# A change to a kernel

A Trainium2 kernel in raw Bass. Each change is traced through the code before it is run; then its result is given, and at the end why.

## The inputs

From the reference program:

~~~python
D_MODEL = 1024
BATCH = 1
SEQ = 512
DEPTH = 1
RMS_EPS = 1e-6
N_MOD = 6
POOL_WINDOWS = (2, 4, 8, 16)
POOL_WIDTH = D_MODEL // 2
POOL_GROUP = POOL_WIDTH // len(POOL_WINDOWS)
MLA_HEADS = 8
QK_NOPE = D_MODEL // 16
QK_ROPE = D_MODEL // 32
V_HEAD = D_MODEL // 16
Q_LORA = D_MODEL // 4
KV_LORA = D_MODEL // 8
ROPE_THETA = 10000.0
Q_BLOCK = 128
MLA_WIDTH = MLA_HEADS * V_HEAD
IN_WIDTH = POOL_WIDTH + Q_LORA + KV_LORA + QK_ROPE + 2 * D_MODEL
PEER_HEADS = 8
PEER_KEYS = 128
PEER_EXPERTS = PEER_KEYS * PEER_KEYS
PEER_QUERY = 256
PEER_TOPK = 16
PEER_CHUNK = 128
kernel_name = "hybrid_pool_mla_peer_block"
_drawn_inputs = setup_inputs
def setup_inputs(seed: int = 0) -> dict:
    key = jax.random.key(seed)
    ks = jax.random.split(key, 24)
    L, D = DEPTH, D_MODEL
    def nrm(k, shape, scale):
        return jax.random.normal(k, shape, jnp.float32) * scale
    def gain(k, shape):
        return 1.0 + nrm(k, shape, 0.01)
    return {
        "x": nrm(ks[0], (BATCH, SEQ, D), 1.0),
        "c": nrm(ks[1], (BATCH, D), 1.0),
        "w_ada": nrm(ks[2], (L, D, N_MOD * D), 0.5 * D ** -0.5),
        "b_ada": nrm(ks[3], (L, N_MOD * D), 0.01),
        "g_pre1": gain(ks[4], (L, D)),
        "g_post1": gain(ks[5], (L, D)),
        "w_in": nrm(ks[6], (L, D, IN_WIDTH), D ** -0.5),
        "w_pool_group": nrm(ks[7], (L, len(POOL_WINDOWS), POOL_GROUP, POOL_GROUP), POOL_GROUP ** -0.5),
        "pool_scale": 1.0 + nrm(ks[8], (L, POOL_WIDTH), 0.1),
        "w_pool_o": nrm(ks[9], (L, POOL_WIDTH, D), POOL_WIDTH ** -0.5),
        "g_q_lat": gain(ks[10], (L, Q_LORA)),
        "w_q_up": nrm(ks[11], (L, Q_LORA, MLA_HEADS * (QK_NOPE + QK_ROPE)), Q_LORA ** -0.5),
        "g_kv_lat": gain(ks[12], (L, KV_LORA)),
        "w_kv_up": nrm(ks[13], (L, KV_LORA, MLA_HEADS * (QK_NOPE + V_HEAD)), KV_LORA ** -0.5),
        "w_mla_o": nrm(ks[14], (L, MLA_WIDTH, D), MLA_WIDTH ** -0.5),
        "w_out": nrm(ks[15], (L, D, D), D ** -0.5),
        "g_pre2": gain(ks[16], (L, D)),
        "g_post2": gain(ks[17], (L, D)),
        "w_query": nrm(ks[18], (L, D, PEER_HEADS * PEER_QUERY), D ** -0.5),
        "sub_keys1": nrm(ks[19], (L, PEER_HEADS, PEER_KEYS, PEER_QUERY // 2), (PEER_QUERY // 2) ** -0.5),
        "sub_keys2": nrm(ks[20], (L, PEER_HEADS, PEER_KEYS, PEER_QUERY // 2), (PEER_QUERY // 2) ** -0.5),
        "expert_u": nrm(ks[21], (L, PEER_EXPERTS, D), D ** -0.5),
        "expert_v": nrm(ks[22], (L, PEER_EXPERTS, D), 0.1),
    }
def setup_inputs(seed=0):
    import zlib
    import numpy as np
    out = dict(_drawn_inputs(seed))
    spreads = {}
    factors = {'g_pre1': 3.284, 'g_post1': 3.279, 'g_q_lat': 8.0, 'g_kv_lat': 6.67, 'g_post2': 8.0}
    for name, (base, spread) in spreads.items():
        noise = np.random.default_rng([zlib.crc32(name.encode()), seed]).standard_normal(out[name].shape)
        drawn = base * np.exp(spread * noise) if base else spread * noise
        out[name] = __import__('jax').numpy.asarray(drawn.astype(out[name].dtype))
    for name, factor in factors.items():
        out[name] = (out[name] * factor).astype(out[name].dtype)
    return out
~~~

## The kernel

This version passes the check below. Parts that the changes do not touch are left out, as marked.

~~~python
from contextlib import ExitStack
import concourse.bass as bass
from concourse import mybir
F32 = mybir.dt.float32
F32R = mybir.dt.float32r
BF16 = mybir.dt.bfloat16
U32 = mybir.dt.uint32
ALU = mybir.AluOpType
ACT = mybir.ActivationFunctionType
AX_X = mybir.AxisListType.X
P = 128
SEQ, D = 512, 1024
NT, ND = SEQ // P, D // P
HALF = 512
# ... lines 15 to 19 left out
SM_SCALE = float(QK) ** -0.5
EPS = 1e-6
RH, TOPK, KEYS = 8, 16, 128
# ... lines 23 to 43 stand in the diff
E_FIRST, E_BETWEEN, E_BESIDE, E_TAIL = 6, 4, TURNS // 2, 6
GOUT = 8
# ... lines 46 to 50 left out
def build(nc, x, c_col, b_ada, g_pre1, g_post1, g_pre2, g_post2, g_q, g_kv, wstream, w_q_up, w_kv_up,
# ... lines 52 to 58 left out
    with ctx:
        def sem(name):
            return ctx.enter_context(nc.semaphore(name))
        def at(name, kb, shape, dt=F32):
            return nc.alloc_sbuf_tensor_at(name, shape, dt, offset=base + int(kb * 1024))
        bank = [ctx.enter_context(nc.psum_tensor(f"bank{i}", [P, HALF], F32)) for i in range(8)]
        h = at("h", 0, [P, NT, D])
        mod = at("mod", 16, [P, 6, D])
        ident = at("ident", 40, [P, P])
        iota = at("iota", 40.5, [P, P])
        stat = at("stat", 41, [P, 96])
        SS1, SSL, SSZ, SSH, SSY = 0, 8, 16, 24, 32
        ones = at("ones", 41.5, [P, P])
# ... lines 72 to 75 left out
        xh = at("xh", 42, [P, ND, SEQ], F32R)
        xl = at("xl", 58, [P, ND, SEQ], F32R)
        ring = at("ring", 74, [P, RING, 4, HALF])
        w2 = at("w2", 98, [P, 2, 2, 4, HALF], F32R)
        QT = at("QT", 98, [QK, HEADS, SEQ])
        KT = at("KT", 114, [QK, HEADS, SEQ])
        ga = at("ga", 130, [P, 2, D])
# ... lines 83 to 88 left out
        csm = at("csm", 141, [P, 2, ND])
        nmax = at("nmax", 141.125, [P, UNITS])
# ... lines 91 to 96 stand in the diff
        wkvu = at("wkvu", 162.5, [P, HEADS * (NOPE + VH)])
        wqu = at("wqu", 166.5, [P, 2, HEADS * QK])
        latT = at("latT", 172.5, [P, 3, SEQ])
        xrow = at("xrow", 178.5, [P, 2, D])
# ... lines 101 to 131 left out
        v_part = at("v_part", 90, [P, 2, 2, 2, D], F32R)
        w_part = at("w_part", 122, [P, 2, 2, 2, SEQ], F32R)
        yacc = at("yacc", 138, [P, NT, D])
        g_in = at("g_in", 154, [P, 2, 2, SEQ])
        w_full = at("w_full", 162, [P, 2, SEQ])
        act_in = at("act_in", 195, [P, 2, 2, SEQ])
# ... lines 138 to 145 stand in the diff
        s_pool_in = sem("pool_tables_loaded")
        s_key = sem("keys_loaded")
        s_ring = [sem(f"block_loaded{i}") for i in range(RING)]
        s_half = sem("half_used")
        s_sig_c = sem("sigmoid_c")
        s_ada = sem("ada_block_used")
        s_adp = sem("ada_psum")
        s_mod = sem("mod_chunk")
        s_whi2 = sem("weight_high")
        s_wlo2 = sem("weight_low")
# ... lines 156 to 161 stand in the diff
        s_xp = sem("xpool_psum")
        s_xps = sem("xpool_ready")
# ... lines 164 to 202 left out
        s_xl = sem("x_low_ready")
# ... lines 204 to 236 left out
        s_chain = sem("dve_chain")
# ... lines 238 to 249 left out
            two(s_z, NT * (c + 1))
        for n in range(4):
# ... lines 252 to 258 stand in the diff
            engine.wait_ge(s_ptr, w + 1)
            if w >= 2:
# ... lines 261 to 263 left out
        block = ctx.enter_context(nc.Block())
# ... lines 265 to 277 stand in the diff
                    sp.dma_start(dst[:], src).then_inc(s_pool_in, 16)
                sp.dma_start(gq[:], g_q.to_broadcast([P, Q_LORA])).then_inc(s_tab, 16)
                sp.dma_start(gkv[:], g_kv.to_broadcast([P, KV_LORA])).then_inc(s_tab, 16)
# ... lines 281 to 283 left out
            for j, (kind, b) in enumerate(STREAM):
                if j >= RING:
                    k0, b0 = STREAM[j - RING]
                    sp.wait_ge(s_ada if k0 == "A" else s_wlo2, b0 + 1)
                sp.dma_start(ring[:, j % RING, :, :], wstream[j].rearrange("p (k n) -> p k n", k=4)
# ... lines 289 to 311 stand in the diff
            def early_pair(n, s):
# ... lines 313 to 379 left out
        def _(pool):
            nc.gpsimd.memset(ones[:], 1.0)
            nc.gpsimd.memset(mod[:, 0:2, :], 0.0).then_inc(s_zero, 1)
            def low_weight(b):
                pool.wait_ge(s_whi2, b + 1)
                nc.gpsimd.tensor_tensor(w2[:, b % 2, 1, :, :], ring[:, PLACE["W", b] % RING, :, :],
                                        w2[:, b % 2, 0, :, :].bitcast(F32), ALU.subtract).then_inc(s_wlo2, 1)
            for b in range(N_W):
                if b == W_MERGE:
                    pool.wait_ge(s_ktr, NT)
                    nc.gpsimd.memset(mod[:, 2:6, :], 0.0).then_inc(s_zero, 1)
                low_weight(b)
            def low_u(k, s, e):
                pool.wait_ge(s_uhi, k + 1)
                hi, lo = (u_part[:, e, r, :, :].rearrange("p k n -> p (k n)") for r in (0, 1))
                nc.gpsimd.tensor_tensor(lo, raw_u[:, s, e, :], hi.bitcast(F32), ALU.subtract).then_inc(s_ulo, 1)
            def low_v(j, s):
                for e in range(2):
                    pool.wait_ge(s_vhi, j * 2 + (e + 1))
                    nc.gpsimd.tensor_tensor(v_part[:, s, e, 1, :], raw_v[:, s, e, :],
                                            v_part[:, s, e, 0, :].bitcast(F32), ALU.subtract).then_inc(s_vlo, 1)
# ... lines 401 to 419 left out
        def _(act):
            a = nc.scalar
            act.wait_ge(s_c, 16)
            a.activation(csm[:, 1, :], csm[:, 0, :], ACT.Sigmoid).then_inc(s_sig_c, 1)
            def high_weight(b):
                j = PLACE["W", b]
                act.wait_ge(s_ring[j % RING], 16 * (j // RING + 1))
                if b >= 2:
                    act.wait_ge(*freed[b - 2])
                a.activation(w2[:, b % 2, 0, :, :], ring[:, j % RING, :, :], ACT.Copy).then_inc(s_whi2, 1)
            def high_x(i, n, b0=4):
                act.wait_ge(s_xtr, n)
                for b in range(2):
                    last = a.activation(xh[:, 4 * b:4 * b + 4, i * P:(i + 1) * P],
                                        bank[b0 + 2 * (i % 2) + b][:].rearrange("p (k t) -> p k t", k=4), ACT.Copy)
                last.then_inc(s_xT, 1)
            act.wait_ge(s_x, 16 * (NT + 1))
            for i in range(NT):
                last = a.activation(squares[:, i, :], h[:, i, :], ACT.Square, accum_out=stat[:, SS1 + i:SS1 + i + 1])
# ... lines 439 to 450 stand in the diff
                act.wait_ge(s_xp, i + 1)
                a.activation(xpool[:, i, :], bank[i][:], ACT.Copy).then_inc(s_xps, 1)
# ... lines 453 to 461 left out
            a.activation(stat[:, SSL:SSL + 2 * NT], stat[:, SSL:SSL + 2 * NT], ACT.Sqrt).then_inc(s_std, 1)
            for g in range(POOL_G):
                act.wait_ge(s_yp, g + 1)
                a.activation(ypT[:, 0, g, :], bank[2 + g % 2][:], ACT.Copy, scale=psc[:, g:g + 1]).then_inc(s_yph, 1)
            for i in range(NT):
                act.wait_ge(s_ltr, i + 1)
                a.activation(latT[:, :, i * P:(i + 1) * P],
                             bank[4 + i][:, 0:3 * P].rearrange("p (k t) -> p k t", k=3), ACT.Copy).then_inc(s_latT, 1)
            def q_rows(i):
# ... lines 471 to 473 left out
                for b in range(2):
                    last = a.activation(qs[:, i % 2, 4 * b:4 * b + 4, :],
                                        bank[b][:, 0:4 * QK].rearrange("p (h n) -> p h n", h=4), ACT.Copy,
                                        scale=SM_SCALE)
# ... lines 478 to 490 left out
            for u in range(STEPS):
# ... lines 492 to 501 left out
                if u >= HEADS + 3 and (u - HEADS - 3) % HEADS == 0:
                    i = (u - HEADS - 3) // HEADS
                    act.wait_ge(s_otr, i + 1)
                    a.activation(oT[:, 0, :, i * P:(i + 1) * P], bank[5][:].rearrange("p (k t) -> p k t", k=4),
                                 ACT.Copy).then_inc(s_oTh, 1)
# ... lines 507 to 511 left out
            for c in range(2):
# ... lines 513 to 521 left out
                high_weight(b)
# ... lines 523 to 529 stand in the diff
                    act.wait_ge(s_z, NT * c + i + 1)
                    a.activation(zz[:, i, c * HALF:(c + 1) * HALF], bank[4 * c + i][:], ACT.Copy).then_inc(s_zs, 1)
# ... lines 532 to 539 left out
            a.activation(stat[:, SSZ:SSZ + 4], stat[:, SSZ:SSZ + 4], ACT.Sqrt).then_inc(s_std, 1)
            high_weight(b + 1)
            b += 2
            for i in range(NT):
                act.wait_ge(s_h1, i + 1)
                last = a.activation(squares2[:, i, :], h[:, i, :], ACT.Square, accum_out=stat[:, SSH + i:SSH + i + 1])
            last.then_inc(s_sq, 1)
# ... lines 547 to 553 stand in the diff
                for m in range(4):
# ... lines 555 to 557 left out
                    a.activation(qT[:, m, :], bank[m][:], ACT.Copy).then_inc(s_qT, 1)
                if b < N_W:
# ... lines 560 to 562 left out
            def high_u(k, s, e, loads):
                act.wait_ge(s_ul[s], loads)
                a.activation(u_part[:, e, 0, :, :].rearrange("p k n -> p (k n)"), raw_u[:, s, e, :],
                             ACT.Copy).then_inc(s_uhi, 1)
# ... lines 567 to 577 left out
            def early_pairs(n0, count):
# ... lines 579 to 585 stand in the diff
                for e in range(2):
# ... lines 587 to 594 left out
            for i in range(NT):
# ... lines 596 to 599 left out
                with act.Fori(0, E_BESIDE // 2) as it:
                    for s in range(2):
                        for e in range(2):
# ... lines 603 to 605 left out
                            for q in range(QUADS):
                                act.wait_ge(s_gmm, it * (4 * QUADS) +
                                            (QUADS + (i * TURNS + turn) * QUADS + q + 1))
                                a.activation(gate_t[:, :, bass.ds(it * (16 * QUADS) + (turn * 4 * QUADS + 4 * q), 4)],
                                             bank[q][:].rearrange("p (t k) -> p k t", t=4),
                                             ACT.Copy).then_inc(s_gev, 1)
# ... lines 612 to 619 left out
            def high_v(j, s, loads):
                act.wait_ge(s_vl[s], loads)
                for e in range(2):
                    a.activation(v_part[:, s, e, 0, :], raw_v[:, s, e, :], ACT.Copy).then_inc(s_vhi, 1)
            def high_w(j, s, e):
                act.wait_ge(s_w, j * 2 + (e + 1))
                a.activation(w_part[:, s, e, 0, :], w_full[:, e, :], ACT.Copy).then_inc(s_whi, 1)
# ... lines 627 to 661 left out
            a.activation(stat[:, SSY:SSY + 4], stat[:, SSY:SSY + 4], ACT.Sqrt).then_inc(s_std, 1)
        @block.vector
        def _(dve):
            v = nc.vector
            count = [0]
            def link(ins):
# ... lines 668 to 674 stand in the diff
                                           1.0 / w, EPS, ALU.mult, ALU.add)
# ... lines 676 to 703 stand in the diff
                else:
                    last = v.tensor_copy(m, p)
                last.then_inc(s_mod, 1)
            def low_x(i, n, b0=4):
                dve.wait_ge(s_xT, n)
                for b in range(2):
                    k = slice(4 * b, 4 * b + 4)
                    last = v.tensor_tensor(xl[:, k, i * P:(i + 1) * P],
                                           bank[b0 + 2 * (i % 2) + b][:].rearrange("p (k t) -> p k t", k=4),
# ... lines 713 to 732 stand in the diff
            dve.wait_ge(s_tab, 16 * 8)
            def low_yp(g):
                dve.wait_ge(s_yph, g + 1)
                v.scalar_tensor_tensor(ypT[:, 1, g, :], bank[2 + g % 2][:], psc[:, g:g + 1],
                                       ypT[:, 0, g, :].bitcast(F32), ALU.mult, ALU.subtract).then_inc(s_ypT, 1)
# ... lines 738 to 746 left out
            for i in range(NT):
                scaled(lat[:, i, 0:Q_LORA], lat[:, i, 0:Q_LORA], stat[:, SSL + i:SSL + i + 1], gq[:])
                scaled(lat[:, i, Q_LORA:Q_LORA + KV_LORA], lat[:, i, Q_LORA:Q_LORA + KV_LORA],
                       stat[:, SSL + NT + i:SSL + NT + i + 1], gkv[:]).then_inc(s_ln, 1)
# ... lines 751 to 784 left out
            for i in range(NT):
# ... lines 786 to 792 stand in the diff
                    b = bank[SCORE_BANK[u % 3]]
                    diag = b[:, i * P:(i + 1) * P]
                    link(v.tensor_tensor(diag, diag, mask[:], ALU.add))
# ... lines 796 to 800 left out
                if u >= HEADS + 2 and (u - HEADS - 2) % HEADS == 0:
# ... lines 802 to 807 left out
                    v.tensor_tensor(osb[:], bank[4][:].rearrange("p (h n) -> p h n", h=HEADS),
                                    rinv[:, 8 * i:8 * i + 8].unsqueeze(2).to_broadcast([P, HEADS, VH]),
                                    ALU.mult).then_inc(s_o, 1)
                if u >= HEADS + 3 and (u - HEADS - 3) % HEADS == 0:
                    i = (u - HEADS - 3) // HEADS
# ... lines 813 to 822 stand in the diff
                    for i in range(NT):
# ... lines 824 to 826 left out
                        last = v.tensor_tensor(r, bank[4 * g + i][:], r, ALU.mult)
                        if g == 0:
                            last.then_inc(s_yad, 1)
                        else:
# ... lines 831 to 865 stand in the diff
                    for k in range(n):
                        last = v.max(vals(k)[:, lo:hi], src(k))
                    link(last)
                    for k in range(n):
                        last = v.max_index(idx(k)[:, lo:hi], vals(k)[:, lo:hi], src(k))
                    link(last)
# ... lines 872 to 891 left out
            for i in range(NT):
# ... lines 893 to 898 left out
                v.tensor_tensor(gexp[:, 0, :, :], best_v[:], best_v[:, :, 0:1].to_broadcast([P, RH, TOPK]),
                                ALU.subtract).then_inc(s_bv, 1)
# ... lines 901 to 912 left out
                v.tensor_tensor(picks[:, 2, :].rearrange("p (h k) -> p h k", h=RH), gexp[:, 1, :, :],
                                gsum[:, 1, :].unsqueeze(2).to_broadcast([P, RH, TOPK]), ALU.mult).then_inc(s_pk, 1)
# ... lines 915 to 917 left out
                with dve.Fori(0, E_BESIDE // 2) as it:
                    for turn in range(4):
                        for q in range(QUADS):
                            dve.wait_ge(s_gmm, it * (4 * QUADS) + ((i * TURNS + turn) * QUADS + q + 1))
                            for t in range(4):
                                def col(r):
# ... lines 924 to 929 left out
            def weigh(j, s, act_rows, loads, early_loads=None, add=None):
# ... lines 931 to 933 left out
                for e in range(2):
                    if early_loads is None:
                        dve.wait_ge(s_gelu, j * 2 + (2 * EARLY + e + 1))
                    v.tensor_tensor(w_full[:, e, :], act_rows[:, s, e, :], g_in[:, s, e, :], ALU.mult).then_inc(s_w, 1)
# ... lines 938 to 940 left out
                    v.tensor_tensor(w_part[:, s, e, 1, :], w_full[:, e, :], w_part[:, s, e, 0, :].bitcast(F32),
                                    ALU.subtract).then_inc(s_wlo, 1)
# ... lines 943 to 947 left out
            def adder(j):
                def add(r):
                    dve.wait_ge(s_y, j * YJ + (r + 1))
                    o = yacc[:, r // 2, (r % 2) * HALF:(r % 2 + 1) * HALF]
                    v.tensor_tensor(o, bank[r % YB][:], o, ALU.add).then_inc(s_yd, 1)
# ... lines 953 to 969 left out
            for i in range(NT):
                link(scaled(yacc[:, i, :], yacc[:, i, :], stat[:, SSY + i:SSY + i + 1], mod[:, GATE2, :]))
                v.tensor_tensor(h[:, i, :], h[:, i, :], yacc[:, i, :], ALU.add).then_inc(s_fin, 1)
        @block.tensor
        def _(pe):
            def matmul(o, l, r, first, last):
                return nc.tensor.matmul(o, l, r, start=bool(first), stop=bool(last))
            def split(b):
                pe.wait_ge(s_wlo2, b + 1)
# ... lines 979 to 989 stand in the diff
                return last
            def row_blocks(rows):
# ... lines 992 to 1001 stand in the diff
                    for i in range(NT):
                        for k in range(4):
                            for r, (xp, wp) in enumerate(PASSES):
                                last = matmul(bank[banks + i][:, 0:n],
                                              (xl if xp else xh)[:, 4 * kh + k, i * P:(i + 1) * P],
                                              w2[:, (b0 + kh) % 2, wp, k, 0:n], kh + k + r == 0,
                                              kh and k == 3 and r == 2)
                        if kh:
# ... lines 1010 to 1018 stand in the diff
            def pool(g):
# ... lines 1020 to 1078 left out
                    lift(i + 1)
                turn(i)
# ... lines 1081 to 1086 stand in the diff
                        pe.wait_ge(s_exp, u - 2)
                    matmul(bank[SCORE_BANK[u % 3]][:, 0:(i + 1) * P], QT[:, hd, i * P:(i + 1) * P],
# ... lines 1089 to 1117 left out
            for c in range(2):
                if c:
                    pe.wait_ge(s_yad, NT)
                project(W_MERGE + 6 * c, 0, s_gp)
                if c:
# ... lines 1123 to 1128 stand in the diff
                    split(b)
                    for i in range(NT):
                        pe.wait_ge(s_sg, 2 * NT * c + NT * g + i + 1)
                        for k in range(4):
                            for r, (xp, wp) in enumerate(PASSES):
                                last = matmul(bank[4 * g + i][:], src[:, xp, k, i * P:(i + 1) * P],
                                              w2[:, b % 2, wp, k, :], k + r == 0, k == 3 and r == 2)
                        last.then_inc(signal, 1)
# ... lines 1137 to 1162 stand in the diff
                    pe.wait_ge(s_qT, 4 * n + m + 1)
                    if n:
# ... lines 1165 to 1169 left out
            for n in range(4):
                for kh in range(KH):
# ... lines 1172 to 1183 left out
                    if not kh:
                        last.then_inc(s_half, 1)
# ... lines 1186 to 1203 left out
            for i in range(NT):
# ... lines 1205 to 1222 left out
                count = E_BETWEEN if i + 1 < NT else E_TAIL
# ... lines 1224 to 1226 left out
            def combine(j, s):
                pe.wait_ge(s_wlo, j * 2 + 2)
                pe.wait_ge(s_vlo, j * 2 + 2)
                for r in range(YJ):
# ... lines 1231 to 1233 left out
                    col = slice((r % 2) * HALF, (r % 2 + 1) * HALF)
# ... lines 1235 to 1254 left out
def kernel(**inputs):
# ... lines 1256 to 1260 left out
    def blocks(w, n_chunks=None):
        rows, cols = w.shape
        b = w.reshape(rows // HALF, 4, P, cols // HALF, HALF).transpose(3, 0, 2, 1, 4)
        return b.reshape(cols // HALF, rows // HALF, P, 4 * HALF)
    def stream():
        ada = blocks(a["w_ada"][0])
        w_in = a["w_in"][0]
        pool_w = blocks(w_in[:, 0:HALF])
        lat_w = np.zeros((D, HALF), w_in.dtype)
# ... lines 1270 to 1277 stand in the diff
        parts += list(blocks(a["w_out"][0])) + list(blocks(a["w_query"][0]))
        weights = np.concatenate(parts)
        return np.stack([(modulation if kind == "A" else weights)[i] for kind, i in STREAM])
    def tables():
        band = np.zeros((P, 3, POOL_G, P), f)
        for g, w in enumerate((2, 4, 8, 16)):
# ... lines 1284 to 1294 left out
        sin = np.concatenate([-sin, sin], 1).reshape(NT, P, ROPE).transpose(1, 0, 2)
        mask = np.where(np.arange(P)[None, :] <= np.arange(P)[:, None], f(0), f(-1e30)).astype(f)
        return band, cos, sin, mask
    band, cos, sin, mask = tables()
    k12 = np.concatenate([a["sub_keys1"][0], a["sub_keys2"][0]], axis=0)
    ins = [
# ... lines 1301 to 1307 stand in the diff
        ("w_kv_up", a["w_kv_up"][0]),
        ("w_group", a["w_pool_group"][0].transpose(1, 0, 2)),
        ("pool_scale", a["pool_scale"][0].reshape(POOL_G, P).T),
        ("keys", k12.transpose(2, 0, 1)),
        ("pool_band", band), ("rope_cos", cos), ("rope_sin", sin),
        ("ident", np.eye(P, dtype=f)), ("mask", mask),
# ... lines 1314 to 1319 left out
    for name, v in ins:
        v = np.ascontiguousarray(v)
        arrays[f"in_{name}"] = v
        args.append(nc.dram_tensor(f"in_{name}", v.shape, mybir.dt.from_np(v.dtype), kind="ExternalInput").ap())
    args.append(nc.dram_tensor("out_0", (SEQ, D), F32, kind="ExternalOutput").ap())
# ... lines 1325 to 1327 left out
~~~

## The check

Each version is built for the chip and then run in the instruction-level simulator with its race detector on. The run must end, and the outputs must be finite and agree with the reference within bounds. A version can fail by a data race, a semaphore race, a deadlock, NaN or inf, wrong values, a read of memory that it has not written, or a refusal by the build. The simulator fills memory that was never written with NaN and refuses most reads of bytes that still belong to an earlier tile. The race detector takes semaphore waits and drains, with what follows from them, as order. Queue order serves between TensorE's matmuls and transposes, except in the row-tile case below; on another engine it does not order a compute instruction's write after an earlier compute instruction's read, whatever the distance. It also counts as data races, when nothing orders them, two engines on one PSUM bank and 32-partition quadrant, reads included; two matmuls from different row tiles of one tiling mode into one bank and quadrant; and two Pool instructions in which different Q7 cores both read or both write the same 16 partitions, the cores being counted from each operand's start partition. A wait on an engine's compute instruction covers its earlier compute instructions. Most reads of SBUF or PSUM bytes last written under another tensor's name are refused, padding included.

## Change 1, to the kernel above

~~~diff
--- before.py
+++ after.py
@@ -23,21 +23,24 @@
 SIDES = 2 * RH
 NEG = -3.0e38
 KH = 2
-ADA_FIRST, ADA_REST = 4, 8
+ADA_FIRST, ADA_ATT, ADA_MERGE = 4, 4, 4
 W_IN = 0
 W_MERGE = W_IN + 2 * KH
 W_OUT = W_MERGE + 2 * 6
 W_QUERY = W_OUT + 2 * KH
 N_W = W_QUERY + 4 * KH
-N_A = KH * (ADA_FIRST + ADA_REST)
 RING = 3
-STREAM = [("A", i) for i in range(KH * ADA_FIRST)] + [("W", i) for i in range(W_MERGE)]
-for _t in range(KH * ADA_REST):
-    STREAM += [("W", W_MERGE + _t), ("A", KH * ADA_FIRST + _t)]
-STREAM += [("W", i) for i in range(W_QUERY, N_W)]
+STREAM = [("A", 0), ("A", 1), ("W", W_IN), ("A", 2), ("A", 3), ("A", 4), ("A", 5), ("A", 6), ("W", W_IN + 1), ("A", 7)]
+STREAM += [("W", i) for i in range(W_IN + KH, W_MERGE)]
+STREAM += [("A", KH * ADA_FIRST + i) for i in range(KH * ADA_ATT)]
+STREAM += [("W", W_MERGE), ("W", W_MERGE + 1)]
+for _t in range(KH * ADA_MERGE):
+    STREAM += [("A", KH * (ADA_FIRST + ADA_ATT) + _t), ("W", W_MERGE + 2 + _t)]
+STREAM += [("W", i) for i in range(W_MERGE + 2 + KH * ADA_MERGE, N_W)]
 PLACE = {block: j for j, block in enumerate(STREAM)}
 SHIFT1, SCALE1, GATE1, SHIFT2, SCALE2, GATE2 = range(6)
-ADA_ORDER = [SCALE1, SHIFT1, GATE1, SHIFT2, SCALE2, GATE2]
+CHUNKS = [(SCALE1, 0), (SHIFT1, 0), (SCALE1, 1), (SHIFT1, 1)]
+CHUNKS += [(vec, half) for vec in (GATE1, SHIFT2, SCALE2, GATE2) for half in range(2)]
 PAIRS = KEYS // 2
 QUADS = 4
 TURNS = P // (4 * QUADS)
@@ -91,6 +94,9 @@
         rsum = at("rsum", 141.25, [P, UNITS])
         rinv = at("rinv", 141.375, [P, UNITS])
         psc = at("psc", 141.5, [P, POOL_G])
+        gcol = at("gcol", 142, [P, ND])
+        mcol = at("mcol", 142.125, [P, 2, ND])
+        xT = at("xT", 186.5, [P, ND, SEQ])
         squares = at("squares", 146.5, [P, 4, D])
         ypT = at("ypT", 146.5, [P, 2, POOL_G, SEQ], F32R)
         oT = at("oT", 162.5, [P, 2, 4, SEQ], F32R)
@@ -138,8 +144,9 @@
         squares3 = at("squares3", 74, [P, 4, D])
         s_c = sem("c_loaded")
         s_x = sem("x_loaded")
+        s_gc = sem("gain_column_loaded")
         s_g1 = sem("gains1_loaded")
-        s_g2 = sem("gains2_loaded")
+        s_g2 = sem("gain2_loaded")
         s_zero = sem("modulation_zeroed")
         s_bias = sem("bias_loaded")
         s_tab = sem("tables_loaded")
@@ -156,6 +163,13 @@
         s_sq = sem("squares_summed")
         s_var = sem("variance")
         s_std = sem("std")
+        s_r1 = sem("rstd1")
+        s_xs = sem("x_scaled")
+        s_x1tr = sem("x_rows_transposed")
+        s_xraw = sem("xT_read")
+        s_xm = sem("xT_modulated")
+        s_x1h = sem("x1_high")
+        s_x1l = sem("x1_low")
         s_xn = sem("x_normed")
         s_xtr = sem("x_transposed")
         s_xT = sem("xT_ready")
@@ -252,7 +266,8 @@
             two(s_q, 4 * (n + 1))
         assert len(freed) == N_W
         SCORE_BANK = (0, 1, 6)
-        ADA_BANK = [0, 1, 2, 3, 4, 5, 6, 7, 0, 1, 2, 3]
+        ADA_BANK = [4] * ADA_FIRST + [7] * ADA_ATT + [4, 5, 6, 7]
+        ATT_ADA = 4 * KH + 2
         STEPS = UNITS + 6
         def read_prT(engine, copy, w):
             n = w // HEADS + 1
@@ -265,13 +280,14 @@
         @block.sync
         def _(sp):
             sp.dma_start(csm[:, 0, :], c_col).then_inc(s_c, 16)
+            sp.dma_start(ident[:], ident_in).then_inc(s_x, 16)
+            for i in range(NT):
+                sp.dma_start(h[:, i, :], x[i * P:(i + 1) * P, :]).then_inc(s_x, 16)
+            sp.wait_ge(s_zero, 1)
+            sp.dma_start(mod[0:1, 0:2, :], b_ada[0:2, :].unsqueeze(0)).then_inc(s_bias, 16)
             def early_tables():
-                for i in range(NT):
-                    sp.dma_start(h[:, i, :], x[i * P:(i + 1) * P, :]).then_inc(s_x, 16)
-                sp.dma_start(ident[:], ident_in).then_inc(s_x, 16)
-                sp.wait_ge(s_zero, 1)
-                sp.dma_start(mod[0:1, 0:2, :], b_ada[0:2, :].unsqueeze(0)).then_inc(s_bias, 16)
-                sp.dma_start(ga[:, 0, :], g_pre1.to_broadcast([P, D])).then_inc(s_g1, 16)
+                sp.dma_start(gcol[:], g_pre1).then_inc(s_gc, 16)
+                sp.dma_start(ga[:, 0, :], g_pre2.to_broadcast([P, D])).then_inc(s_g1, 16)
                 sp.dma_start(ga[:, 1, :], g_post1.to_broadcast([P, D])).then_inc(s_g1, 16)
             def tables():
                 for dst, src in ((band, pool_band), (wgr, w_group), (psc, pool_scale)):
@@ -289,23 +305,21 @@
                              ).then_inc(s_ring[j % RING], 16)
                 if j == RING - 1:
                     early_tables()
-                if (kind, b) == ("W", 1):
+                if (kind, b) == ("W", W_IN + KH):
                     tables()
-                if (kind, b) == ("W", W_MERGE):
+                if (kind, b) == ("A", KH * ADA_FIRST + RING - 1):
                     sp.wait_ge(s_zero, 2)
                     sp.dma_start(mod[0:1, 2:6, :], b_ada[2:6, :].unsqueeze(0)).then_inc(s_bias, 16)
-                    sp.wait_ge(s_mod, ADA_FIRST)
-                    sp.dma_start(ga[:, 0, :], g_pre2.to_broadcast([P, D])).then_inc(s_g2, 16)
-                if (kind, b) == ("W", W_QUERY):
+                if (kind, b) == ("W", W_MERGE + 2):
                     sp.wait_ge(s_mod, ADA_FIRST + 2)
                     sp.dma_start(ga[:, 1, :], g_post2.to_broadcast([P, D])).then_inc(s_g2, 16)
                 if (kind, b) == ("W", W_QUERY + 1):
-                    sp.wait_ge(s_mod, ADA_FIRST + ADA_REST)
+                    sp.wait_ge(s_mod, len(CHUNKS))
                     sp.dma_start(key_sb[:], keys).then_inc(s_key, 16)
             sp.wait_ge(s_h1, NT)
             sp.dma_start(h_scratch, h[:].rearrange("p i n -> p (i n)")).then_inc(s_hout, 16)
             sp.wait_ge(s_hout, 16)
-            sp.wait_ge(s_xn, 2 * NT)
+            sp.wait_ge(s_xn, NT)
             def load_u(n, s):
                 sp.dma_start(raw_u[:, s, :, :], expert_u[bass.ds(n, 1)].rearrange("o p e n -> (o p) e n")
                              ).then_inc(s_ul[s], 16)
@@ -439,12 +453,35 @@
             last.then_inc(s_sq, 1)
             act.wait_ge(s_var, 1)
             a.activation(stat[:, SS1:SS1 + 4], stat[:, SS1:SS1 + 4], ACT.Sqrt).then_inc(s_std, 1)
+            def scale_x(i):
+                if i >= 2:
+                    act.wait_ge(s_x1tr, i - 1)
+                a.activation(xrow[:, i % 2, :], h[:, i, :], ACT.Copy, scale=stat[:, SS1 + i:SS1 + i + 1]
+                             ).then_inc(s_xs, 1)
+            def read_xT(i):
+                act.wait_ge(s_x1tr, i + 1)
+                for b in range(2):
+                    last = a.activation(xT[:, 4 * b:4 * b + 4, i * P:(i + 1) * P],
+                                        bank[2 * i + b][:].rearrange("p (k t) -> p k t", k=4), ACT.Copy)
+                last.then_inc(s_xraw, 1)
+            def high_x1(d):
+                act.wait_ge(s_xm, d + 1)
+                a.activation(xh[:, d, :], xT[:, d, :], ACT.Copy).then_inc(s_x1h, 1)
+            act.wait_ge(s_r1, 1)
+            scale_x(0)
+            scale_x(1)
+            read_xT(0)
+            scale_x(2)
+            read_xT(1)
+            scale_x(3)
             high_weight(0)
-            high_x(0, 1)
-            high_x(1, 2)
+            read_xT(2)
+            read_xT(3)
+            for d in range(ND // 2):
+                high_x1(d)
             high_weight(1)
-            high_x(2, 3)
-            high_x(3, 4)
+            for d in range(ND // 2, ND):
+                high_x1(d)
             high_weight(2)
             act.wait_ge(s_pool_in, 48)
             for i in range(NT):
@@ -523,7 +560,7 @@
                 high_weight(b + 1)
                 b += 2
             for i in range(NT):
-                high_x(i, NT + i + 1, 0)
+                high_x(i, i + 1, 0)
             for c in range(2):
                 high_weight(b)
                 for i in range(NT):
@@ -547,7 +584,7 @@
             act.wait_ge(s_var, 4)
             a.activation(stat[:, SSH:SSH + 4], stat[:, SSH:SSH + 4], ACT.Sqrt).then_inc(s_std, 1)
             for i in range(NT):
-                high_x(i, 2 * NT + i + 1)
+                high_x(i, NT + i + 1)
             for n in range(4):
                 if b < N_W:
                     high_weight(b)
@@ -579,7 +616,7 @@
                 with act.Fori(0, count // 2) as it:
                     for s in range(2):
                         early_pair(it * 16, it * 2 + (n0 + s), s, n0)
-            act.wait_ge(s_xn, 2 * NT)
+            act.wait_ge(s_xn, NT)
             for e in range(2):
                 high_u(e, 0, e, 16)
             for n in range(2):
@@ -668,7 +705,7 @@
                 count[0] += 1
                 ins.then_inc(s_chain, 1)
                 dve.wait_ge(s_chain, count[0])
-            def rstd(col, n, width, stage):
+            def rstd(col, n, width, stage, signal=None):
                 dve.wait_ge(s_sq, stage)
                 for k, w in enumerate(width):
                     last = v.tensor_scalar(stat[:, col + n * k:col + n * (k + 1)], stat[:, col + n * k:col + n * (k + 1)],
@@ -676,28 +713,53 @@
                 last.then_inc(s_var, 1)
                 dve.wait_ge(s_std, stage)
                 m = n * len(width)
-                link(v.reciprocal(stat[:, col:col + m], stat[:, col:col + m]))
+                last = v.reciprocal(stat[:, col:col + m], stat[:, col:col + m])
+                if signal is None:
+                    link(last)
+                else:
+                    last.then_inc(signal, 1)
             def scaled(o, rows, r, g):
                 return v.scalar_tensor_tensor(o, rows, r, g, ALU.mult, ALU.mult)
             dve.wait_ge(s_sig_c, 1)
             link(v.tensor_tensor(csm[:, 1, :], csm[:, 0, :], csm[:, 1, :], ALU.mult))
+            before = []
+            def ada_piece(i, k):
+                q, kh = divmod(i, KH)
+                vec, half = CHUNKS[q]
+                j = PLACE["A", i]
+                m = mod[:, vec, half * HALF:(half + 1) * HALF]
+                if k == 0:
+                    dve.wait_ge(s_ring[j % RING], 16 * (j // RING + 1))
+                if before:
+                    dve.wait_ge(*before.pop())
+                last = v.scalar_tensor_tensor(m, ring[:, j % RING, k, :],
+                                              csm[:, 1, 4 * kh + k:4 * kh + k + 1], m, ALU.mult, ALU.add)
+                if k < 3:
+                    count[0] += 1
+                    last.then_inc(s_chain, 1)
+                    before.append((s_chain, count[0]))
+                else:
+                    last.then_inc(s_ada, 1)
+                    before.append((s_ada, i + 1))
             def ada_block(i):
-                q, kh = divmod(i, KH)
-                j = PLACE["A", i]
-                m = mod[:, ADA_ORDER[q // 2], (q % 2) * HALF:(q % 2 + 1) * HALF]
-                dve.wait_ge(s_ring[j % RING], 16 * (j // RING + 1))
                 for k in range(4):
-                    last = v.scalar_tensor_tensor(m, ring[:, j % RING, k, :],
-                                                  csm[:, 1, 4 * kh + k:4 * kh + k + 1], m, ALU.mult, ALU.add)
-                    if k < 3:
-                        link(last)
-                last.then_inc(s_ada, 1)
-                dve.wait_ge(s_ada, i + 1)
+                    ada_piece(i, k)
+            def ada_column(q):
+                dve.wait_ge(s_adp, q + 1)
+                vec, half = CHUNKS[q]
+                cols = slice(4 * half, 4 * half + 4)
+                p = bank[ADA_BANK[q]][:, 4 * q:4 * q + 4]
+                if vec == SCALE1:
+                    v.scalar_tensor_tensor(mcol[:, 0, cols], p, 1.0, gcol[:, cols], ALU.add, ALU.mult
+                                           ).then_inc(s_mod, 1)
+                else:
+                    v.tensor_copy(mcol[:, 1, cols], p).then_inc(s_mod, 1)
             def ada_back(q):
                 dve.wait_ge(s_adp, q + 1)
-                vec, cols = ADA_ORDER[q // 2], slice((q % 2) * HALF, (q % 2 + 1) * HALF)
+                vec, half = CHUNKS[q]
+                cols = slice(half * HALF, (half + 1) * HALF)
                 m, p = mod[:, vec, cols], bank[ADA_BANK[q]][:]
-                if vec in (SCALE1, SCALE2):
+                if vec == SCALE2:
                     last = v.scalar_tensor_tensor(m, p, 1.0, ga[:, 0, cols], ALU.add, ALU.mult)
                 elif vec in (GATE1, GATE2):
                     last = v.tensor_tensor(m, p, ga[:, 1, cols], ALU.mult)
@@ -713,20 +775,26 @@
                                            xh[:, k, i * P:(i + 1) * P].bitcast(F32), ALU.subtract)
                 last.then_inc(s_xl, 1)
             dve.wait_ge(s_bias, 16)
-            for i in range(KH * ADA_FIRST):
-                ada_block(i)
-            dve.wait_ge(s_g1, 32)
-            rstd(SS1, NT, [D], 1)
-            for q in range(ADA_FIRST):
-                ada_back(q)
-            dve.wait_ge(s_mod, ADA_FIRST)
-            for i in range(NT):
-                if i >= 2:
-                    low_x(i - 2, i - 1)
-                link(scaled(xrow[:, i % 2, :], h[:, i, :], stat[:, SS1 + i:SS1 + i + 1], mod[:, SCALE1, :]))
-                v.tensor_tensor(xrow[:, i % 2, :], xrow[:, i % 2, :], mod[:, SHIFT1, :], ALU.add).then_inc(s_xn, 1)
-            low_x(2, 3)
-            low_x(3, 4)
+            ada_block(0)
+            rstd(SS1, NT, [D], 1, s_r1)
+            for c in range(2):
+                for i in range(1 if c == 0 else 2 * KH, 2 * KH * (c + 1)):
+                    ada_block(i)
+                if c == 0:
+                    dve.wait_ge(s_gc, 16)
+                for q in range(2 * c, 2 * c + 2):
+                    ada_column(q)
+                dve.wait_ge(s_mod, 2 * c + 2)
+                dve.wait_ge(s_xraw, NT)
+                def low_x1(d):
+                    dve.wait_ge(s_x1h, d + 1)
+                    v.tensor_tensor(xl[:, d, :], xT[:, d, :], xh[:, d, :].bitcast(F32), ALU.subtract).then_inc(s_x1l, 1)
+                for d in range(4 * c, 4 * c + 4):
+                    v.tensor_scalar(xT[:, d, :], xT[:, d, :], mcol[:, 0, d:d + 1], mcol[:, 1, d:d + 1],
+                                    ALU.mult, ALU.add).then_inc(s_xm, 1)
+                    if d > 4 * c:
+                        low_x1(d - 1)
+                low_x1(4 * c + 3)
             for i in range(NT):
                 dve.wait_ge(s_lp, i + 1)
                 v.tensor_copy(lat[:, i, :], bank[4 + i][:, 0:LAT]).then_inc(s_lat, 1)
@@ -786,7 +854,13 @@
                 if i + 1 < NT:
                     kv_rows(i + 1)
                 read_KT(i)
+            dve.wait_ge(s_bias, 32)
+            dve.wait_ge(s_g1, 32)
             for u in range(STEPS):
+                if u < 4 * KH * ADA_ATT:
+                    ada_piece(KH * ADA_FIRST + u // 4, u % 4)
+                if u >= ATT_ADA + 2 and (u - ATT_ADA - 2) % (4 * KH) == 0:
+                    ada_back(ADA_FIRST + (u - ATT_ADA - 2) // (4 * KH))
                 if u < UNITS:
                     i = u // HEADS
                     dve.wait_ge(s_sc, u + 1)
@@ -813,10 +887,9 @@
                     dve.wait_ge(s_oTh, i + 1)
                     v.tensor_tensor(oT[:, 1, :, i * P:(i + 1) * P], bank[5][:].rearrange("p (k t) -> p k t", k=4),
                                     oT[:, 0, :, i * P:(i + 1) * P].bitcast(F32), ALU.subtract).then_inc(s_oT, 1)
-            dve.wait_ge(s_bias, 32)
-            a0 = KH * ADA_FIRST
+            a0 = KH * (ADA_FIRST + ADA_ATT)
             for c in range(2):
-                for _ in range(4):
+                for _ in range(4 - c):
                     ada_block(a0)
                     a0 += 1
                 for g, s in ((0, s_ya), (1, s_yb)):
@@ -831,35 +904,27 @@
                             link(last)
                             dve.wait_ge(s_yad, NT * c + i + 1)
                             v.tensor_tensor(sg[:, c, i, :], sg[:, c, i, :], r, ALU.add).then_inc(s_mg, 1)
-                    ada_block(a0)
-                    a0 += 1
-            for i in range(NT):
-                low_x(i, NT + i + 1, 0)
+                    if c == 0 and g == 0:
+                        ada_block(a0)
+                        a0 += 1
+            for i in range(NT):
+                low_x(i, i + 1, 0)
             dve.wait_ge(s_g2, 16)
-            for _ in range(4):
-                ada_block(a0)
-                a0 += 1
-            for q in range(ADA_FIRST, ADA_FIRST + 4):
+            for q in range(ADA_FIRST + ADA_ATT, len(CHUNKS)):
                 ada_back(q)
             rstd(SSZ, NT, [D], 3)
-            dve.wait_ge(s_mod, ADA_FIRST + 4)
+            dve.wait_ge(s_mod, len(CHUNKS))
             for i in range(NT):
                 link(scaled(zz[:, i, :], zz[:, i, :], stat[:, SSZ + i:SSZ + i + 1], mod[:, GATE1, :]))
                 v.tensor_tensor(h[:, i, :], h[:, i, :], zz[:, i, :], ALU.add).then_inc(s_h1, 1)
-            ada_back(ADA_FIRST + 4)
-            ada_back(ADA_FIRST + 5)
             dve.wait_ge(s_h1, NT)
             rstd(SSH, NT, [D], 4)
-            dve.wait_ge(s_mod, ADA_FIRST + 6)
             for i in range(NT):
                 link(scaled(zz[:, i, :], h[:, i, :], stat[:, SSH + i:SSH + i + 1], mod[:, SCALE2, :]))
                 v.tensor_tensor(zz[:, i, :], zz[:, i, :], mod[:, SHIFT2, :], ALU.add).then_inc(s_xn, 1)
                 if i >= 1:
-                    low_x(i - 1, 2 * NT + i)
-            low_x(NT - 1, 3 * NT)
-            dve.wait_ge(s_g2, 32)
-            ada_back(ADA_FIRST + 6)
-            ada_back(ADA_FIRST + 7)
+                    low_x(i - 1, NT + i)
+            low_x(NT - 1, 2 * NT)
             def top16(vals, idx, src, n):
                 for part in range(2):
                     lo, hi = 8 * part, 8 * part + 8
@@ -979,11 +1044,17 @@
             PASSES = ((0, 0), (0, 1), (1, 0))
             def ada_sum(q):
                 pe.wait_ge(s_ada, KH * (q + 1))
-                m = mod[:, ADA_ORDER[q // 2], (q % 2) * HALF:(q % 2 + 1) * HALF]
+                vec, half = CHUNKS[q]
+                m = mod[:, vec, half * HALF:(half + 1) * HALF]
                 matmul(bank[ADA_BANK[q]][:], ones[:], m, True, True).then_inc(s_adp, 1)
-            pe.wait_ge(s_zero, 1)
-            for q in range(ADA_FIRST):
-                ada_sum(q)
+            def ada_sum_columns(q):
+                pe.wait_ge(s_ada, KH * (q + 1))
+                vec, half = CHUNKS[q]
+                for k in range(4):
+                    col = half * HALF + k * P
+                    last = matmul(bank[ADA_BANK[q]][:, 4 * q + k:4 * q + k + 1], mod[:, vec, col:col + P],
+                                  ones[:, 0:1], True, True)
+                last.then_inc(s_adp, 1)
             def transpose_rows(rows, banks):
                 for k in range(ND):
                     last = nc.tensor.transpose(bank[banks + k // 4][:, (k % 4) * P:(k % 4 + 1) * P], rows(k), ident[:])
@@ -992,10 +1063,8 @@
                 return lambda k: rows[:, k * P:(k + 1) * P]
             pe.wait_ge(s_x, 16 * (NT + 1))
             for i in range(NT):
-                pe.wait_ge(s_xn, i + 1)
-                if i >= 2:
-                    pe.wait_ge(s_xl, i - 1)
-                transpose_rows(row_blocks(xrow[:, i % 2, :]), 4 + 2 * (i % 2)).then_inc(s_xtr, 1)
+                pe.wait_ge(s_xs, i + 1)
+                transpose_rows(row_blocks(xrow[:, i % 2, :]), 2 * i).then_inc(s_x1tr, 1)
             def project(b0, banks, signal, n=HALF):
                 for kh in range(KH):
                     split(b0 + kh)
@@ -1010,9 +1079,22 @@
                             last.then_inc(signal, 1)
                     if not kh:
                         last.then_inc(s_half, 1)
-            pe.wait_ge(s_mod, ADA_FIRST)
-            pe.wait_ge(s_xl, NT)
-            project(W_IN, 0, s_xp)
+            pe.wait_ge(s_zero, 1)
+            pe.wait_ge(s_xraw, NT)
+            for kh in range(KH):
+                for q in range(2 * kh, 2 * kh + 2):
+                    ada_sum_columns(q)
+                split(W_IN + kh)
+                for k in range(4):
+                    pe.wait_ge(s_x1l, 4 * kh + k + 1)
+                    for i in range(NT):
+                        for r, (xp, wp) in enumerate(PASSES):
+                            last = matmul(bank[i][:], (xl if xp else xh)[:, 4 * kh + k, i * P:(i + 1) * P],
+                                          w2[:, kh, wp, k, :], kh + k + r == 0, kh and k == 3 and r == 2)
+                        if kh and k == 3:
+                            last.then_inc(s_xp, 1)
+                if not kh:
+                    last.then_inc(s_half, 1)
             project(W_IN + KH, 4, s_lp, LAT)
             pe.wait_ge(s_xps, NT)
             pe.wait_ge(s_pool_in, 48)
@@ -1081,6 +1163,11 @@
             pe.wait_ge(s_QT, NT)
             pe.wait_ge(s_KT, NT)
             for u in range(STEPS):
+                if u >= ATT_ADA and (u - ATT_ADA) % (4 * KH) == 0:
+                    q = ADA_FIRST + (u - ATT_ADA) // (4 * KH)
+                    if q > ADA_FIRST:
+                        pe.wait_ge(s_mod, q)
+                    ada_sum(q)
                 if u < UNITS:
                     i, hd = divmod(u, HEADS)
                     if u >= 3:
@@ -1123,6 +1210,7 @@
                     pe.wait_ge(s_mg, NT)
                 else:
                     pe.wait_ge(s_oT, NT)
+                    pe.wait_ge(s_mod, ADA_FIRST + ADA_ATT)
                 project(W_MERGE + 6 * c + 2, 4, s_gp)
                 for g, (src, signal) in enumerate(((ypT, s_ya), (oT, s_yb))):
                     b = W_MERGE + 6 * c + 4 + g
@@ -1137,26 +1225,23 @@
             for i in range(NT):
                 pe.wait_ge(s_mg, NT + i + 1)
                 if i >= 2:
-                    pe.wait_ge(s_xl, NT + i - 1)
+                    pe.wait_ge(s_xl, i - 1)
                 if i == 0:
                     pe.wait_ge(s_yad, 2 * NT)
                 transpose_rows(lambda k: sg[:, k // 4, i, (k % 4) * P:(k % 4 + 1) * P], 2 * (i % 2)).then_inc(s_xtr, 1)
-            pe.wait_ge(s_xl, 2 * NT)
-            for q in range(ADA_FIRST, ADA_FIRST + 4):
+            for q in range(ADA_FIRST + ADA_ATT, len(CHUNKS)):
                 ada_sum(q)
+            pe.wait_ge(s_xl, NT)
             project(W_OUT, 0, s_z)
-            pe.wait_ge(s_mod, ADA_FIRST + 4)
+            pe.wait_ge(s_mod, len(CHUNKS))
             project(W_OUT + KH, 4, s_z)
             pe.wait_ge(s_zs, 2 * NT)
-            for q in range(ADA_FIRST + 4, ADA_FIRST + ADA_REST):
-                ada_sum(q)
-            for i in range(NT):
-                pe.wait_ge(s_xn, NT + i + 1)
+            for i in range(NT):
+                pe.wait_ge(s_xn, i + 1)
                 if i >= 2:
-                    pe.wait_ge(s_xl, 2 * NT + i - 1)
+                    pe.wait_ge(s_xl, NT + i - 1)
                 transpose_rows(row_blocks(zz[:, i, :]), 4 + 2 * (i % 2)).then_inc(s_xtr, 1)
-            pe.wait_ge(s_xl, 3 * NT)
-            pe.wait_ge(s_mod, ADA_FIRST + ADA_REST)
+            pe.wait_ge(s_xl, 2 * NT)
             def score(n):
                 for m in range(4):
                     side = (m % 2) * RH + 2 * n + m // 2
@@ -1270,8 +1355,7 @@
         lat_w[:, 0:LAT] = w_in[:, HALF:HALF + LAT]
         gates = blocks(w_in[:, HALF + LAT:])
         pool_o, mla_o = blocks(a["w_pool_o"][0]), blocks(a["w_mla_o"][0])
-        order = [2 * vec + half for vec in ADA_ORDER for half in range(2)]
-        modulation = np.concatenate([ada[q] for q in order])
+        modulation = np.concatenate([ada[2 * vec + half] for vec, half in CHUNKS])
         parts = [pool_w[0], blocks(lat_w)[0]]
         for c in range(2):
             parts += [gates[c], gates[2 + c], pool_o[c], mla_o[c]]
@@ -1301,7 +1385,7 @@
         ("x", a["x"][0]),
         ("c_col", a["c"][0].reshape(ND, P).T),
         ("b_ada", a["b_ada"][0].reshape(6, D)),
-        ("g_pre1", a["g_pre1"]), ("g_post1", a["g_post1"]), ("g_pre2", a["g_pre2"]), ("g_post2", a["g_post2"]),
+        ("g_pre1", a["g_pre1"][0].reshape(ND, P).T), ("g_post1", a["g_post1"]), ("g_pre2", a["g_pre2"]), ("g_post2", a["g_post2"]),
         ("g_q", a["g_q_lat"]), ("g_kv", a["g_kv_lat"]),
         ("wstream", stream()),
         ("w_q_up", a["w_q_up"][0].reshape(2, P, HEADS * QK).transpose(1, 0, 2)),
~~~

### Trace

1. Hunks in order.
- Constants: STREAM is reordered. CHUNKS gives column chunks q = 0..3 (SCALE1/SHIFT1 halves) and row chunks q = 4..11.
- SBUF: gcol at 142 (32 B), mcol at 142.125 (64 B), xT at 186.5 (16 KiB).
- Semaphores: s_gc, s_r1, s_xs, s_x1tr, s_xraw, s_xm, s_x1h, s_x1l.
- ADA_BANK: 4 four times, 7 four times, then 4, 5, 6, 7.
- SP: x and ident move ahead of the ring; g_pre1 is loaded as a column; the b_ada rest, the gains and the tables move.
- ACT: scales x rows, reads the transposes into xT, makes xh per d.
- DVE: ada_piece with `before`, ada_column, modulation of xT, low parts per d, pieces inside attention, fewer backs later.
- PE: ada_sum_columns, transposes into banks 2i and 2i+1, first projection k-outer; ada sums in attention on bank 7; later waits renumbered.
- Host: order of modulation blocks, shape of g_pre1.

2. Ring. j = 0..11 is A0 A1 W0 A2 A3 A4 A5 A6 W1 A7 W2 W3. The load of j=3 waits s_ada>=1, j=5 waits s_wlo2>=1, j=8 (W1) waits s_ada>=5, j=9 (A7) waits s_ada>=6, j=11 waits s_wlo2>=2. Can W0 block? `high_weight(0)` follows scale_x(3), which needs s_x1tr>=2; the PE transposes need only s_x>=80 and s_xs. Those come after s_r1, which needs ada_block(0), s_sq and s_std. A0's load waits only for `s_zero, 1`, which Pool's first memsets give, so this advances.
Can W1 block? A4 is summed after DVE finishes c=0, which needs s_x1h up to 4. ACT issues high_x1(0..3) before high_weight(1). No cycle there.

3. Counts of blocks. W_MERGE=4, W_OUT=16, W_QUERY=20, N_W=28. The stream holds A0..A7, W0..W3, A8..A15, W4, W5, then A16/W6 up to A23/W13, then W14..W27. Each block appears once. In the merge DVE takes 4 blocks and 1 more at c=0, then 3 at c=1: 8, which matches A16..A23.

4. xrow and transposes. scale_x(2) waits s_x1tr>=1 before rewriting slot 0; scale_x(3) waits >=2. PE row i goes to banks 2i, 2i+1: i=0 in 0,1; i=3 in 6,7. ACT reads row i after s_x1tr>=i+1, and different rows use different banks. PE then waits `s_xraw, NT` before anything else enters those banks. Closed by that wait.

5. xT. ACT writes it whole; DVE waits `s_xraw, NT` before tensor_scalar d. ACT reads xT[d] after s_xm>=d+1; DVE low_x1(d) waits s_x1h>=d+1, which comes after ACT and after its own write's s_xm. xh and xl reach the PE through s_x1l>=4kh+k+1. The last s_x1l, 8, covers xl[7]. Whether another tensor of the omitted lines shares 186.5..202.5 cannot be told from the print.

6. Modulation columns, math. ada_sum_columns computes mod[:,128 columns].T @ ones[:,0:1], one column per k: bank 4 columns 4q+k. q=0 gives SCALE1 half 0 in columns 0..3; q=3 gives 12..15. Each matmul has start True and stands alone, so clearing has_written bits loses no data. mcol[:,0,d] = (1+scale)*gcol[d], with g_pre1 reshaped to (ND,P).T: value right. All operands are fp32; the DVE has one PSUM input.

7. Modulation columns, order. Is bank 4 ever written by PE while DVE reads it? PE at kh=0: q=0 waits `s_ada, KH * (q + 1)` = 2, four matmuls, s_adp=1. Then q=1 waits s_ada>=4, four matmuls into the same bank 4, s_adp=2. DVE at c=0: blocks 1, 2, 3 raise s_ada to 4, then s_gc, then ada_column(0) waits only s_adp>=1 and reads bank 4 columns 0..3.
When s_ada reaches 4, PE is free to run the q=1 matmuls and DVE is free to run ada_column(0). The q=1 matmuls signal s_adp=2, which DVE waits for only in ada_column(1), after the read. PE has no wait on s_mod between q=0 and q=1. Thus neither precedes the other. Both touch bank 4 on all four quadrants (output is 128 partitions). Disjoint columns do not help: the Trainium skill's PSUM page says two engines on one bank and quadrant collide even at different addresses.

8. Could another wait order them? The PE wait before them is `s_zero, 1` and `s_xraw, NT`, both from other engines and not later than the read. s_xraw is awaited by DVE only after both columns. At kh=1: q=2 waits s_ada>=6, which follows ada_column(1) on DVE, whose completion s_mod>=2 DVE awaited; that is ordered. q=3 waits s_ada>=8, and ada_column(2) waits s_adp>=3 only, so q=3's write against column 2's read is again unordered. The former code gave each q its own bank, 0..7, so its sums and reads never shared one.

9. Attention sums. q=4 at u=10 needs s_ada 10; pieces through u=7 give it. For q>4 `pe.wait_ge(s_mod, q)` precedes the next write to bank 7, so reads there are closed. q=7 at u=34, back at u=36, inside STEPS=38. Any other user of bank 7 then would be in omitted lines.

10. Merge end. q=8..11 go to banks 4..7, one each, after s_mg>=2NT; project(W_OUT+KH, 4) waits s_mod>=12. Closed by that line.

11. Bias and zero. Pool zeroes mod[2:6] after s_ktr; SP waits s_zero>=2 before the row; DVE waits s_bias>=32 ahead of the attention pieces. The PE's dependence passes through s_ada. Closed.

12. Weighing. The certain unordered pair is the PE write of chunk 1 into bank 4 against the DVE read of chunk 0, repeated for chunks 3 and 2. It does not depend on timing for a detector based on waits, and it occurs early, ahead of the unseen overlaps. Values would be right and nothing deadlocks, so the forecast is a PSUM bank data race.

Verdict before the run: it fails with a data race (chance of passing: 5 in 100).

### Result

The version failed with a data race.

~~~text
PsumBankConflict: PSUM bank conflict (core 0): PE WRITE(bank4) and the earlier DVE READ(bank4) both use PSUM bank 4, partitions 0-31, and nothing orders them: the earlier instruction is DVE instruction #20 and engine PE is only synchronized with DVE instructions through #19.
Prior Instruction I-3076 : DVE TensorScalarPtr wait:S[ada_psum]>=1 out=[dt.float32@mcol_78_set:[[16, 128], [1, 4]]] in=[dt.float32@bank4_set:[[512, 128], [1, 4]], 1, dt.float32@gcol_77_set:[[8, 128], [1, 4]]] op0=AluOpType.add reverse0=False op1=AluOpType.mult reverse1=False apply_transpose=False is_tensor_scalar_addr=False is_scalar_tensor_tensor=True is_tensor_tensor_scan=False negate_second_output=False  update:S[mod_chunk]++1
Current Instruction I-10271 :  PE Matmult wait:S[ada_block_used]>=4 out=[dt.float32@bank4_set+4:[[512, 128], [1, 1]]] in=[dt.float32@ones_54_set:[[128, 128], [1, 1]], dt.float32@mod_50_set:[[6144, 128], [1, 128]]] start_tensor_calc=True stop_tensor_calc=True tile_size=(128, 128) tile_position=(0, 0) 
~~~

## Trying a fix

Step 7 found this: the DVE read after `ada_psum>=1` is `ada_column(0)`, instruction #20; the PE write at `bank4_set+4` after `ada_block_used>=4` is chunk 1's first matmul. PE must wait for s_mod >= q, which also closes step 8's q=3.

~~~diff
--- before.py
+++ after.py
@@ -1050,4 +1050,6 @@
             def ada_sum_columns(q):
                 pe.wait_ge(s_ada, KH * (q + 1))
+                if q:
+                    pe.wait_ge(s_mod, q)
                 vec, half = CHUNKS[q]
                 for k in range(4):
~~~

Each `ada_column(q)` raises s_mod once its read is done, so the wait puts every later column sum after it. `ada_column(q - 1)` needs only s_adp >= q, already signalled, and no block beyond those chunk q needs, so no cycle arises. Bank 7 has its wait, and banks 4 to 7 at the merge are guarded. The left-out tensors near 142 and 186.5 and the users of bank 7 remain the risk. Chance of passing: 77 in 100.

The patched version passed the check.

The pass confirms that ordering each column sum after the preceding column's read suffices in the simulator; the patched version was not run on a chip. It cures the fault and gives up the overlap of the sums for q=1 and q=3 with those reads; at q=2 step 8's order already held. Beyond q=1 and q=3, no printed place shows the slip. "needs only s_adp >= q" is false for `ada_column(0)`: `s_gc, 16` precedes it. It is also false for `ada_column(2)`, which stands behind the first half's `s_xraw` and `s_x1h` waits. None of these waits depends on the held column sum, so no cycle arises. "PE must wait" is too strong: distinct banks also avoid the conflict.

## Why change 1 failed

The deciding rule is in the stated check and on the Trainium skill's PSUM page: two engines on one bank and quadrant need an order, even at disjoint columns. The kernel before the change used banks 0 to 3 for q = 0 to 3, then `pe.wait_ge(s_mod, ADA_FIRST)`. A chip is exposed too: A3's completion releases both sides. The page gives PSUM_COLLISION, status 1004 and mostly wrong read data when they overlap.

The trace in hindsight. Step 7 decided it, and step 8 shows that no other wait orders the pair. Step 8 is false in "The former code gave each q its own bank, 0..7": the old list has twelve entries, and q = 8 to 11 reuse banks 0 to 3. Only q = 0 to 7 were distinct. The patched version settles for the simulator the doubts left on omitted lines, namely the neighbours of xT in step 5 and any other users of bank 7 in step 9. The second pair, chunk 3's write against chunk 2's read, was not reported, since the run stopped first; in the patched version the same wait, at q=3, orders it.

To carry over. When a change packs several small TensorE results into one PSUM bank and quadrant, check that each later write is ordered against the other engine's read of the earlier result, by a wait of its own or through a chain of waits. Disjoint columns give no protection, and a wait on that engine's earlier instructions does not cover the read.
